# First round of the expert loop written out ahead of the tensor and scalar engine loops, and the scalar loop regrouped by round

A Trainium2 kernel in raw Bass, reviewed for correctness before it was run.

## The reference

~~~python
import math
import jax, jax.numpy as jnp
from jax import lax
import numpy as np
D_MODEL = 1024
BATCH = 1
SEQ = 512
DEPTH = 1
DEC_BATCH = 8
DEC_SEQ = 8
PAST_LEN = 1024
PAGE_SIZE = 128
MIX_WIDTH = D_MODEL
ATTN_WIDTH = MIX_WIDTH // 2
LRU_WIDTH = MIX_WIDTH - ATTN_WIDTH
N_HEADS = 4
V_DIM = ATTN_WIDTH // N_HEADS
QK_DIM = V_DIM // 2
N_LRU_BLOCKS = 8
LRU_BLOCK = LRU_WIDTH // N_LRU_BLOCKS
CONV_W = 4
LRU_C = 8.0
IN_WIDTH = 3 * ATTN_WIDTH + 2 * LRU_WIDTH
N_GROUPS = 4
EXPERTS_PER_GROUP = 8
N_EXPERTS = N_GROUPS * EXPERTS_PER_GROUP
TOP_K = 2
D_EXPERT = D_MODEL // 4
Q_BLOCK = 128
LN_EPS = 1e-5
DEEPNORM_ALPHA = (2 * DEPTH) ** 0.25
DEEPNORM_BETA = (8 * DEPTH) ** -0.25
kernel_name = 'hymba_diffattn_rglru_hmoe_step'
F32 = jnp.float32
def _layer_norm(x, g, b):
    xf = x.astype(F32)
    mu = jnp.mean(xf, axis=-1, keepdims=True)
    var = jnp.mean(jnp.square(xf - mu), axis=-1, keepdims=True)
    return ((xf - mu) * lax.rsqrt(var + LN_EPS) * g + b).astype(x.dtype)
def _split_proj(x, w_in):
    B, S, _ = x.shape
    z = x @ w_in
    q, k, v, xl, gl = jnp.split(
        z, [ATTN_WIDTH, 2 * ATTN_WIDTH, 3 * ATTN_WIDTH, 3 * ATTN_WIDTH + LRU_WIDTH], axis=-1)
    q = q.reshape(B, S, N_HEADS, 2, QK_DIM)
    k = k.reshape(B, S, N_HEADS, 2, QK_DIM)
    v = v.reshape(B, S, N_HEADS, V_DIM)
    return q, k, v, xl, gl
def _diff_lambda(lq1, lk1, lq2, lk2, lam_init):
    return (jnp.exp(jnp.sum(lq1.astype(F32) * lk1.astype(F32)))
            - jnp.exp(jnp.sum(lq2.astype(F32) * lk2.astype(F32))) + lam_init)
def _diff_weights(s, lam):
    p = jax.nn.softmax(s, axis=-1)
    return p[:, :, 0] - lam * p[:, :, 1]
def _attn_prompt(q, k, v, lam):
    B, S = q.shape[:2]
    nb = S // Q_BLOCK
    scale = QK_DIM ** -0.5
    qb = q.reshape(B, nb, Q_BLOCK, N_HEADS, 2, QK_DIM).swapaxes(0, 1)
    kpos = jnp.arange(S)
    v32 = v.astype(F32)
    def block(args):
        qi, i = args
        s = jnp.einsum('bqhmd,bkhmd->bhmqk', qi, k).astype(F32) * scale
        qpos = i * Q_BLOCK + jnp.arange(Q_BLOCK)
        mask = kpos[None, :] <= qpos[:, None]
        s = jnp.where(mask, s, -jnp.inf)
        w = _diff_weights(s, lam)
        return jnp.einsum('bhqk,bkhv->bqhv', w, v32)
    o = lax.map(block, (qb, jnp.arange(nb)))
    return o.swapaxes(0, 1).reshape(B, S, N_HEADS, V_DIM)
def _attn_sample(q, k_new, v_new, k_past, v_past, lam):
    Sd = q.shape[1]
    P = k_past.shape[1]
    scale = QK_DIM ** -0.5
    s_past = jnp.einsum('bqhmd,bkhmd->bhmqk', q, k_past).astype(F32) * scale
    s_new = jnp.einsum('bqhmd,bkhmd->bhmqk', q, k_new).astype(F32) * scale
    causal = jnp.tril(jnp.ones((Sd, Sd), dtype=bool))
    s_new = jnp.where(causal, s_new, -jnp.inf)
    w = _diff_weights(jnp.concatenate([s_past, s_new], axis=-1), lam)
    return (jnp.einsum('bhqk,bkhv->bqhv', w[..., :P], v_past.astype(F32))
            + jnp.einsum('bhqk,bkhv->bqhv', w[..., P:], v_new.astype(F32)))
def _head_rmsnorm(o, g, lam_init):
    of = o.astype(F32)
    of = of * lax.rsqrt(jnp.mean(jnp.square(of), axis=-1, keepdims=True) + LN_EPS)
    return of * g * (1.0 - lam_init)
def _causal_conv(x, buf, w, b):
    S = x.shape[1]
    xp = jnp.concatenate([buf.astype(x.dtype), x], axis=1)
    out = b + sum(w[j] * xp[:, j:j + S] for j in range(CONV_W))
    return out, xp[:, -(CONV_W - 1):]
def _linear_combine(c1, c2):
    a1, b1 = c1
    a2, b2 = c2
    return a1 * a2, a2 * b1 + b2
def _recurrent_branch(xl, gl, conv_buf, h0, conv_w, conv_b, w_a, b_a, w_x, b_x, lam_lru):
    xc, new_buf = _causal_conv(xl, conv_buf, conv_w, conv_b)
    B, S, C = xc.shape
    xb = xc.reshape(B, S, N_LRU_BLOCKS, LRU_BLOCK)
    r = jax.nn.sigmoid(jnp.einsum('bshi,hij->bshj', xb, w_a).astype(F32) + b_a).reshape(B, S, C)
    ig = jax.nn.sigmoid(jnp.einsum('bshi,hij->bshj', xb, w_x).astype(F32) + b_x).reshape(B, S, C)
    log_a = -LRU_C * r * jax.nn.softplus(-lam_lru.astype(F32))
    a = jnp.exp(log_a)
    mult = jnp.sqrt(jnp.maximum(-jnp.expm1(2.0 * log_a), 0.0))
    u = mult * ig * xc.astype(F32)
    u = u.at[:, 0].add(a[:, 0] * h0.astype(F32))
    _, h = lax.associative_scan(_linear_combine, (a, u), axis=1)
    y = h * jax.nn.gelu(gl.astype(F32))
    return y.astype(xl.dtype), h[:, -1].astype(xl.dtype), new_buf
def _merge(o_attn, y_lru, w_out):
    B, S = y_lru.shape[:2]
    cat = jnp.concatenate([o_attn.reshape(B, S, ATTN_WIDTH).astype(y_lru.dtype), y_lru], axis=-1)
    return cat @ w_out
def _hier_moe(t, wgr, bgr, wer, ber, wg, wu, wd):
    T = t.shape[0]
    glog = (t @ wgr).astype(F32) + bgr
    gprob = jax.nn.softmax(glog, axis=-1)
    gid = jnp.argmax(glog, axis=-1)
    gw = jnp.take_along_axis(gprob, gid[:, None], axis=-1)[:, 0]
    elog = ((t @ wer).astype(F32) + ber).reshape(T, N_GROUPS, EXPERTS_PER_GROUP)
    within = jnp.take_along_axis(elog, gid[:, None, None], axis=1)[:, 0]
    vals, idx = lax.top_k(within, TOP_K)
    ew = jax.nn.softmax(vals, axis=-1) * gw[:, None]
    eid = gid[:, None] * EXPERTS_PER_GROUP + idx
    comb = jnp.sum(jax.nn.one_hot(eid, N_EXPERTS, dtype=F32) * ew[..., None], axis=1)
    comb = comb.reshape(T, N_GROUPS, EXPERTS_PER_GROUP)
    y = jnp.zeros((T, t.shape[1]), F32)
    for g in range(N_GROUPS):
        sl = slice(g * EXPERTS_PER_GROUP, (g + 1) * EXPERTS_PER_GROUP)
        h = (jax.nn.silu(jnp.einsum('td,edf->tef', t, wg[sl]).astype(F32))
             * jnp.einsum('td,edf->tef', t, wu[sl]).astype(F32))
        y = y + jnp.einsum('tef,efd->td', h * comb[:, g, :, None], wd[sl].astype(F32))
    return y.astype(t.dtype)
def setup_inputs(seed: int = 0) -> dict:
    key = jax.random.key(seed)
    ks = jax.random.split(key, 32)
    n_pages = PAST_LEN // PAGE_SIZE
    n_phys = (5 * DEC_BATCH * n_pages + 3) // 4
    def nrm(k, shape, scale):
        return jax.random.normal(k, shape, F32) * scale
    x_prompt = nrm(ks[0], (BATCH, SEQ, D_MODEL), 1.0)
    x_sample = nrm(ks[1], (DEC_BATCH, DEC_SEQ, D_MODEL), 1.0)
    cache_k = nrm(ks[2], (DEPTH, n_phys, PAGE_SIZE, N_HEADS, 2 * QK_DIM), 1.0)
    cache_v = nrm(ks[3], (DEPTH, n_phys, PAGE_SIZE, N_HEADS, V_DIM), 1.0)
    state_h = nrm(ks[4], (DEPTH, DEC_BATCH, LRU_WIDTH), 0.5)
    state_conv = nrm(ks[5], (DEPTH, DEC_BATCH, CONV_W - 1, LRU_WIDTH), 1.0)
    page_table = jax.random.permutation(ks[6], n_phys)[:DEC_BATCH * n_pages].reshape(
        DEC_BATCH, n_pages).astype(jnp.int32)
    u = jax.random.uniform(ks[7], (DEPTH, LRU_WIDTH), F32, 0.9, 0.999)
    s = u ** (1.0 / LRU_C)
    lru_lambda = jnp.log(s) - jnp.log1p(-s)
    return {
        'x_prompt': x_prompt,
        'x_sample': x_sample,
        'cache_k': cache_k,
        'cache_v': cache_v,
        'state_h': state_h,
        'state_conv': state_conv,
        'page_table': page_table,
        'w_in': nrm(ks[8], (DEPTH, D_MODEL, IN_WIDTH), D_MODEL ** -0.5),
        'lambda_q1': nrm(ks[9], (DEPTH, QK_DIM), 0.1),
        'lambda_k1': nrm(ks[10], (DEPTH, QK_DIM), 0.1),
        'lambda_q2': nrm(ks[11], (DEPTH, QK_DIM), 0.1),
        'lambda_k2': nrm(ks[12], (DEPTH, QK_DIM), 0.1),
        'subln_g': 1.0 + nrm(ks[13], (DEPTH, V_DIM), 0.02),
        'conv_w': nrm(ks[14], (DEPTH, CONV_W, LRU_WIDTH), CONV_W ** -0.5),
        'conv_b': nrm(ks[15], (DEPTH, LRU_WIDTH), 0.02),
        'w_rg_a': nrm(ks[16], (DEPTH, N_LRU_BLOCKS, LRU_BLOCK, LRU_BLOCK), LRU_BLOCK ** -0.5),
        'b_rg_a': nrm(ks[17], (DEPTH, N_LRU_BLOCKS, LRU_BLOCK), 0.1),
        'w_rg_x': nrm(ks[18], (DEPTH, N_LRU_BLOCKS, LRU_BLOCK, LRU_BLOCK), LRU_BLOCK ** -0.5),
        'b_rg_x': nrm(ks[19], (DEPTH, N_LRU_BLOCKS, LRU_BLOCK), 0.1),
        'lru_lambda': lru_lambda,
        'w_out': nrm(ks[20], (DEPTH, MIX_WIDTH, D_MODEL), DEEPNORM_BETA * MIX_WIDTH ** -0.5),
        'ln1_g': 1.0 + nrm(ks[21], (DEPTH, D_MODEL), 0.02),
        'ln1_b': nrm(ks[22], (DEPTH, D_MODEL), 0.02),
        'w_group_router': nrm(ks[23], (DEPTH, D_MODEL, N_GROUPS), D_MODEL ** -0.5),
        'b_group_router': nrm(ks[24], (DEPTH, N_GROUPS), 0.01),
        'w_expert_router': nrm(ks[25], (DEPTH, D_MODEL, N_EXPERTS), D_MODEL ** -0.5),
        'b_expert_router': nrm(ks[26], (DEPTH, N_EXPERTS), 0.01),
        'w_gate_e': nrm(ks[27], (DEPTH, N_EXPERTS, D_MODEL, D_EXPERT), D_MODEL ** -0.5),
        'w_up_e': nrm(ks[28], (DEPTH, N_EXPERTS, D_MODEL, D_EXPERT), D_MODEL ** -0.5),
        'w_down_e': nrm(ks[29], (DEPTH, N_EXPERTS, D_EXPERT, D_MODEL), DEEPNORM_BETA * D_EXPERT ** -0.5),
        'ln2_g': 1.0 + nrm(ks[30], (DEPTH, D_MODEL), 0.02),
        'ln2_b': nrm(ks[31], (DEPTH, D_MODEL), 0.02),
    }
def reference(x_prompt, x_sample, cache_k, cache_v, state_h, state_conv, page_table,
              w_in, lambda_q1, lambda_k1, lambda_q2, lambda_k2, subln_g,
              conv_w, conv_b, w_rg_a, b_rg_a, w_rg_x, b_rg_x, lru_lambda, w_out,
              ln1_g, ln1_b, w_group_router, b_group_router, w_expert_router, b_expert_router,
              w_gate_e, w_up_e, w_down_e, ln2_g, ln2_b):
    xp, xs = x_prompt, x_sample
    Bp, Sp = xp.shape[:2]
    Bd, Sd = xs.shape[:2]
    past = page_table.shape[1] * PAGE_SIZE
    kp_l, vp_l, hp_l, cp_l, ks_l, vs_l, hs_l, cs_l = [], [], [], [], [], [], [], []
    for l in range(DEPTH):
        lam_init = 0.8 - 0.6 * math.exp(-0.3 * l)
        lam = _diff_lambda(lambda_q1[l], lambda_k1[l], lambda_q2[l], lambda_k2[l], lam_init)
        lru_args = (conv_w[l], conv_b[l], w_rg_a[l], b_rg_a[l], w_rg_x[l], b_rg_x[l], lru_lambda[l])
        q, k, v, xl, gl = _split_proj(xp, w_in[l])
        o = _head_rmsnorm(_attn_prompt(q, k, v, lam), subln_g[l], lam_init)
        y_lru, h_last, cbuf = _recurrent_branch(
            xl, gl, jnp.zeros((Bp, CONV_W - 1, LRU_WIDTH), xp.dtype),
            jnp.zeros((Bp, LRU_WIDTH), F32), *lru_args)
        xp = _layer_norm(DEEPNORM_ALPHA * xp + _merge(o, y_lru, w_out[l]), ln1_g[l], ln1_b[l])
        kp_l.append(k.reshape(Bp, Sp, N_HEADS, 2 * QK_DIM))
        vp_l.append(v)
        hp_l.append(h_last)
        cp_l.append(cbuf)
        q, k, v, xl, gl = _split_proj(xs, w_in[l])
        k_past = cache_k[l, page_table].reshape(Bd, past, N_HEADS, 2, QK_DIM)
        v_past = cache_v[l, page_table].reshape(Bd, past, N_HEADS, V_DIM)
        o = _head_rmsnorm(_attn_sample(q, k, v, k_past, v_past, lam), subln_g[l], lam_init)
        y_lru, h_last, cbuf = _recurrent_branch(xl, gl, state_conv[l], state_h[l], *lru_args)
        xs = _layer_norm(DEEPNORM_ALPHA * xs + _merge(o, y_lru, w_out[l]), ln1_g[l], ln1_b[l])
        ks_l.append(k.reshape(Bd, Sd, N_HEADS, 2 * QK_DIM))
        vs_l.append(v)
        hs_l.append(h_last)
        cs_l.append(cbuf)
        tok = jnp.concatenate([xp.reshape(-1, D_MODEL), xs.reshape(-1, D_MODEL)], axis=0)
        f = _hier_moe(tok, w_group_router[l], b_group_router[l], w_expert_router[l],
                      b_expert_router[l], w_gate_e[l], w_up_e[l], w_down_e[l])
        n_p = Bp * Sp
        xp = _layer_norm(DEEPNORM_ALPHA * xp + f[:n_p].reshape(xp.shape), ln2_g[l], ln2_b[l])
        xs = _layer_norm(DEEPNORM_ALPHA * xs + f[n_p:].reshape(xs.shape), ln2_g[l], ln2_b[l])
    return (xp, xs, jnp.stack(kp_l), jnp.stack(vp_l), jnp.stack(hp_l), jnp.stack(cp_l),
            jnp.stack(ks_l), jnp.stack(vs_l), jnp.stack(hs_l), jnp.stack(cs_l))
_drawn_inputs = setup_inputs
def setup_inputs(seed=0):
    import zlib
    import numpy as np
    out = dict(_drawn_inputs(seed))
    spreads = {}
    factors = {'lambda_q1': 5.547,
     'lambda_k1': 8.0,
     'lambda_k2': 22.04,
     'subln_g': 6.102,
     'b_group_router': 20.39,
     'b_expert_router': 8.0,
     'ln2_g': 7.659,
     'ln2_b': 8.009,
     'lambda_q2': 5.511}
    for name, (base, spread) in spreads.items():
        noise = np.random.default_rng([zlib.crc32(name.encode()), seed]).standard_normal(out[name].shape)
        drawn = base * np.exp(spread * noise) if base else spread * noise
        out[name] = __import__('jax').numpy.asarray(drawn.astype(out[name].dtype))
    for name, factor in factors.items():
        out[name] = (out[name] * factor).astype(out[name].dtype)
    return out
~~~

## The kernel before

This version passed the check below.

Parts that the change does not touch are left out, as marked.

~~~python
from contextlib import ExitStack
import concourse.bass as bass
from concourse import mybir
F32, I32 = mybir.dt.float32, mybir.dt.int32
ALU, ACT, AX = mybir.AluOpType, mybir.ActivationFunctionType, mybir.AxisListType
P = 128
D, SEQ, NB, SD, PAST, PAGE = 1024, 512, 8, 8, 1024, 128
NPG = PAST // PAGE
TS = NB * SD
T = SEQ + TS
NT = (T + P - 1) // P
KD = D // P
NH, W = 4, 512
IN_W = 5 * W
NBLK, BLK = 8, 64
HALF = T // 2
XSEG = SEQ + 3
SSEG = SD + 3
XLW = XSEG + NB * SSEG
NG, EPG, NE, FE = 4, 8, 32, 256
CAP = 64
RING = 3
ROUND0 = 6
ROUNDS = 9
NPAIR = RING * ROUNDS + 1
TAB0 = 2 * RING * (ROUND0 - 1)
NEXTRA = 2 * RING * ROUNDS - NE
MOREQ = 8
ALPHA, EPS, LRU_C = 2.0 ** 0.25, 1e-5, 8.0
LAM_INIT = 0.8 - 0.6
NEG = -1e30
GUW, DW = 2 * KD * FE, 2 * D
TILEW = GUW + DW
A_XT = 0
A_V = 0
A_XL = 4608
A_LRU = A_XL + 4 * XLW + 4
A_KT, A_PE, A_PT, A_TMP = 4608, 4608 + 4 * 1152, 4608 + 6 * 1152, 4608 + 7 * 1152
A_VN = 18560
A_BD = A_VN + NT * W
A_STG = A_BD + 2 * 4 * P
A_MSK = A_STG + 4 * W
A_WIN = 2 * 2 * TILEW
A_CAT = A_WIN + 2 * KD * W
A_KN = A_CAT + KD * T
A_QD = A_KN + NH * T
A_MOE = RING * 2 * TILEW
A_X1T = A_MOE
A_QZ = A_QD + NB * NH * 32
A_RT = A_X1T + KD * T
A_X = A_QZ + NH * 2 * SEQ
A_LN = A_X + NT * D
A_SM = A_LN + 2 * D
A_END = 53180
def build(nc, A, O):
    es = ExitStack()
    with es:
        def sem(name):
            return es.enter_context(nc.semaphore(name))
        arena = es.enter_context(nc.sbuf_tensor("arena", [P, A_END], F32))
        ps = es.enter_context(nc.psum_tensor("ps", [P, 8, 512], F32))
        x1_dram = nc.dram_tensor("x1_rows", (T, D), F32, kind="Internal").ap()
        y_slots = nc.dram_tensor("y_slots", (RING * ROUNDS * P, D), F32, kind="Internal").ap()
# ... lines 64 to 115 left out
        wT = [area(A_TMP + 6 * SEQ + i * SEQ, SEQ) for i in range(2)]
        assert A_TMP + 8 * SEQ <= A_VN and A_LRU + 20 * T <= A_VN
        kpages = [area(A_WIN + i * NPG * W, NPG, W) for i in range(2)]
        vpages = area(A_V, NPG, W)
# ... lines 120 to 161 left out
        L = rtemp(NT, NG + NE)
# ... lines 163 to 178 left out
        assert at + 2 * NT * (P + 2 * NPAIR) <= A_RT
        assert NE - TAB0 == 2 and RING * (ROUNDS - ROUND0) * 2 + 4 == NEXTRA
        s_x = sem("x_in"); s_win = [sem(f"w_in{i}") for i in range(2)]
        s_par = sem("params_in"); s_bdin = sem("gate_blocks_in"); s_pt = sem("page_table_in")
# ... lines 183 to 210 left out
        s_ab = sem("slot_onehots"); s_tab = sem("slot_table_psum"); s_info = sem("routing_done")
        s_wgu = [[sem(f"w_gate_up{i}_{u}") for u in range(2)] for i in range(RING)]
        s_wd = [[sem(f"w_down{i}_{u}") for u in range(2)] for i in range(RING)]
        s_gi = sem("gather_index"); s_gx = sem("rows_gathered"); s_xt = sem("rows_transposed")
        s_xa = sem("xTm_half0"); s_xd = sem("xTm_half1")
        s_gu = [sem(f"gate_up{i}") for i in range(2)]; s_sg = [sem(f"silu{i}") for i in range(2)]
        s_h = [sem(f"hidden{i}") for i in range(2)]; s_ht = [sem(f"hidden_T{i}") for i in range(2)]
        s_hc = [sem(f"hT_ready{i}") for i in range(2)]; s_y = [sem(f"down{i}") for i in range(2)]
        s_yc = [sem(f"y_copied{i}") for i in range(2)]; s_yd = [sem(f"y_stored{i}") for i in range(2)]
        s_xs = sem("x1_scaled")
        s_yg = [sem(f"y_gathered{i}") for i in range(NT)]
# ... lines 222 to 226 left out
        XL, GL, Q, K_, V_ = 3, 4, 0, 1, 2
        ORDER = [XL, GL, Q, K_, V_]
# ... lines 229 to 231 left out
        def _(sp):
# ... lines 233 to 251 left out
            pages(1, cv, vpages, s_vin)
            with sp.Fori(1, NB // 2) as jb:
                for u in range(2):
                    b = 2 * jb + u
# ... lines 256 to 265 left out
            wd = A["w_down_e"][0].rearrange("e f d -> (e f) d")
            def weights(e, slot, u):
                gate, up, down = slot * 2 * TILEW + u * TILEW, slot * 2 * TILEW + u * TILEW + GUW // 2, slot * 2 * TILEW + u * TILEW + GUW
                sp.dma_start(arena[:, gate:up], wg[bass.ds(e * D, D), :].rearrange("(p k) f -> p (k f)", p=P)).then_inc(s_wgu[slot][u], 16)
                sp.dma_start(arena[:, up:down], wu[bass.ds(e * D, D), :].rearrange("(p k) f -> p (k f)", p=P)).then_inc(s_wgu[slot][u], 16)
                sp.dma_start(area(down, 2, D), wd[bass.ds(e * FE, FE), :].rearrange("(a p) d -> p a d", p=P)).then_inc(s_wd[slot][u], 16)
            sp.wait_ge(s_cat, 1)
            sp.wait_ge(s_out, 16 * 6)
            sp.wait_ge(s_kout[0], 16 * 3)
            sp.wait_ge(s_kout[1], 16 * 2)
            for slot in range(RING):
                if slot == RING - 1:
                    sp.wait_ge(s_op, NT)
                for u in range(2):
                    weights(2 * slot + u, slot, u)
            def next_round(r, expert):
                for slot in range(RING):
                    sp.wait_ge(s_y[1], RING * r + slot - (RING - 1))
                    sp.sem_inc(s_sturn, 1)
                    for u in range(2):
                        weights(expert(slot, u), slot, u)
            with sp.Fori(1, ROUND0 - 1) as r:
                next_round(r, lambda slot, u: 2 * RING * r + 2 * slot + u)
            sp.wait_ge(s_info, 1)
            rounds = sp.value_load(info[0:1, 0:1], min_val=ROUND0, max_val=ROUNDS)
            with sp.Fori(ROUND0 - 1, rounds) as r:
                next_round(r, lambda slot, u: sp.value_load(
                    info[0:1, bass.ds(2 * RING * (r - (ROUND0 - 1)) + 2 * slot + u + 1, 1)], min_val=0, max_val=NE - 1))
            for t in range(NT):
                sp.wait_ge(s_fin, t + 1)
# ... lines 296 to 301 left out
        def _(q):
# ... lines 303 to 371 left out
            g.tensor_copy(qcur, qd[:, 0, :, :]).then_inc(s_qc, 1)
            with q.Fori(1, NB) as b:
                query(b)
            q.wait_ge(s_sqm, 1)
# ... lines 376 to 380 left out
            q.wait_ge(s_info, 1)
            rounds = q.value_load(info[0:1, 0:1], min_val=ROUND0, max_val=ROUNDS)
            pairs = q.snap(rounds * RING)
            q.wait_ge(s_x1d, 16 * NT)
            def gather(j):
# ... lines 386 to 390 left out
            gather(0)
            with q.Fori(0, pairs) as j:
                q.wait_ge(s_xt, 2 * j + 2)
                q.wait_ge(s_gx, 16 * j + 16)
                q.wait_ge(s_info, 1)
                gather(j + 1)
            q.wait_ge(s_gx, 16 * pairs + 16)
            q.wait_ge(s_fill, 16 * RING * (ROUNDS - ROUND0))
            q.wait_ge(s_yd[0], 32 * pairs)
            q.wait_ge(s_yd[1], 32 * pairs)
            q.sem_inc(s_turn, 1)
            for t in range(NT):
# ... lines 403 to 423 left out
        def _(pe):
# ... lines 425 to 500 left out
            for n, (i, h) in enumerate(steps):
# ... lines 502 to 509 left out
                pe.wait_ge(s_wc, n + 1)
                if h == 0 and i:
                    pe.wait_ge(s_oc, i)
                for kt in range(i + 1):
                    last = mm(ps[:, 6, h * P:(h + 1) * P], wT[n % 2][:, kt * P:(kt + 1) * P], vn[:, kt, h * P:(h + 1) * P],
                              start=kt == 0, stop=kt == i)
                last.then_inc(s_pvp, 1)
                if h == 1 and i:
                    o_transpose(pe, i - 1)
            o_transpose(pe, NT - 2)
# ... lines 520 to 541 left out
            def sample(jb, u, first):
                b = 2 * jb + u
                pe.wait_ge(s_kin[u], P * jb + P)
                for g in range(NPG):
                    if not (first and g < 2):
                        pe.wait_ge(s_ktc[g % 2], 4 * b + g // 2)
                    for h in range(NH):
                        last = tr(ps[:, 3 + g % 2, h * P:(h + 1) * P], kpages[u][:, g, h * P:(h + 1) * P], ident)
                    last.then_inc(s_ktp[g % 2], 1)
                pe.wait_ge(s_qc, b + 1)
                pe.wait_ge(s_ktc[0], 4 * b + 4)
                pe.wait_ge(s_ktc[1], 4 * b + 4)
                pe.wait_ge(s_exs, b)
                pe.wait_ge(s_cst, 3)
                for c in range(3):
                    for h in range(NH):
                        last = mm(ps[32 * h:32 * h + 32, c, 0:384], qcur[:, h, :], kT[:, h, c * 384:(c + 1) * 384], start=True, stop=True)
                last.then_inc(s_sc, 1)
                if not first:
                    finish(b - 1, 1 - u)
            pe.wait_ge(s_dc, 2)
            sample(0, 0, True)
            sample(0, 1, False)
            with pe.Fori(1, NB // 2) as jb:
                sample(jb, 0, False)
                sample(jb, 1, False)
            finish(NB - 1, 1)
            pe.wait_ge(s_lc, 5)
            pe.wait_ge(s_sq, 1)
            mm(ps[:, 6, 0:NB * 32], ones, oTq.rearrange("p b c -> p (b c)"), start=True, stop=True).then_inc(s_sqm, 1)
            pe.wait_ge(s_cat, 1)
            pe.wait_ge(s_wo, 16)
            def x1_transpose(t):
                pe.wait_ge(s_x1, t + 1)
                for half in range(2):
                    if t:
                        pe.wait_ge(s_x1e[half], t)
                    for kk in range(4):
                        k = 4 * half + kk
                        last = tr(ps[:, 4 + half, kk * P:kk * P + rows(t)], x[0:rows(t), t, k * P:(k + 1) * P], ident[0:rows(t), 0:rows(t)])
                    last.then_inc(s_x1t, 1)
            for t in range(NT):
                if t >= 2:
                    pe.wait_ge(s_opr, t - 1)
                for h in range(2):
                    for k in range(KD):
                        last = mm(ps[0:rows(t), 2 * (t % 2) + h, :], cat[:, k, t * P:t * P + rows(t)], wout[:, k, h * W:(h + 1) * W],
                                  start=k == 0, stop=k == KD - 1)
                last.then_inc(s_op, 1)
                if t:
                    x1_transpose(t - 1)
            x1_transpose(NT - 1)
            for h in range(2):
                pe.wait_ge(s_x1e[h], NT)
            pe.wait_ge(s_rt, 64)
            for h in range(2):
                for k in range(KD):
                    last = mm(ps[0:36, h, 0:HALF], wr[:, k, :], x1T[:, k, h * HALF:(h + 1) * HALF], start=k == 0, stop=k == KD - 1)
            last.then_inc(s_lg, 1)
            pe.wait_ge(s_lgc, 2)
            for t in range(NT):
                last = tr(ps[0:rows(t), 6, t * 36:t * 36 + 36], lgT[0:36, t * P:t * P + rows(t)], ident[0:36, 0:36])
            last.then_inc(s_lgt, 1)
            pe.wait_ge(s_oh, 1)
            mm(ps[:, 0, 0:NT * NE], tri, ohs.rearrange("p t e -> p (t e)"), start=True, stop=True)
            mm(ps[:, 1, 0:NT * NE], ones, ohs.rearrange("p t e -> p (t e)"), start=True, stop=True).then_inc(s_rk, 1)
            pe.wait_ge(s_ab, 1)
            for n in range(2 * NT):
                last = mm(ps[:, 2, 0:NPAIR], posoh[:, n, :], pairoh[:, n, :], start=n == 0, stop=n == 2 * NT - 1)
            last.then_inc(s_tab, 1)
            pe.wait_ge(s_info, 1)
            rounds = pe.value_load(info[0:1, 0:1], min_val=ROUND0, max_val=ROUNDS)
            def rows_transpose(j):
                pe.wait_ge(s_gx, 16 * j + 16)
                for half in range(2):
                    for kk in range(4):
                        k = 4 * half + kk
                        last = tr(ps[:, 2 + half, kk * P:(kk + 1) * P], xg.rearrange("p (c k) -> p k c", k=KD)[:, k, :], ident)
                    last.then_inc(s_xt, 1)
            rows_transpose(0)
            def pair(r, slot):
                j = RING * r + slot
                pe.wait_ge(s_xa, j + 1)
                pe.wait_ge(s_xd, j + 1)
                for u in range(2):
                    pe.wait_ge(s_wgu[slot][u], 32 * r + 32)
                    pe.wait_ge(s_info, 1)
                    gu = area(slot * 2 * TILEW + u * TILEW, 2, KD, FE)
                    for k in range(KD):
                        for fh in range(2):
                            last = mm(ps[fh * 64:fh * 64 + 64, u, 0:256], xTm[:, k, u * CAP:(u + 1) * CAP], gu[:, :, k, fh * P:(fh + 1) * P],
                                      start=k == 0, stop=k == KD - 1)
                    last.then_inc(s_gu[u], 1)
                def hidden_transpose(u):
                    pe.wait_ge(s_h[u], j + 1)
                    tr(ps[:, 4, u * P:(u + 1) * P], hid[u], ident).then_inc(s_ht[u], 1)
                def down(u):
                    pe.wait_ge(s_hc[u], j + 1)
                    pe.wait_ge(s_wd[slot][u], 16 * r + 16)
                    pe.wait_ge(s_yc[u], j)
                    pe.wait_ge(s_info, 1)
                    dn = area(slot * 2 * TILEW + u * TILEW + GUW, 2, D)
                    for fh in range(2):
                        for dh in range(2):
                            last = mm(ps[dh * 64:dh * 64 + 64, 5 + u, :], hT[u][:, fh * CAP:(fh + 1) * CAP], dn[:, fh, dh * W:(dh + 1) * W],
                                      start=fh == 0, stop=fh == 1)
                    last.then_inc(s_y[u], 1)
                hidden_transpose(0)
                rows_transpose(j + 1)
                down(0)
                hidden_transpose(1)
                down(1)
            with pe.Fori(0, rounds) as r:
                for slot in range(RING):
                    pair(r, slot)
        @block.scalar
        def _(act):
            a = nc.scalar
            act.wait_ge(s_zero, 1)
            for n in range(RING * ROUND0, RING * ROUNDS):
                act.dma_start(y_slots[n * P:(n + 1) * P, :], zeros).then_inc(s_fill, 16)
            act.dma_start(ptab[0:1, 0:NB * NPG], A["page_table"].rearrange("b n -> (b n)").unsqueeze(0)).then_inc(s_pt, 16)
            for n, name in enumerate(("lambda_q1", "lambda_k1", "lambda_q2", "lambda_k2")):
                act.dma_start(lamv[:, n, :], A[name][0:1, :].to_broadcast([P, BLK])).then_inc(s_ln1, 16)
            act.dma_start(g08, A["subln_g"][0].unsqueeze(1)).then_inc(s_ln1, 16)
            act.dma_start(lng, A["ln1_g"][0:1, :].to_broadcast([P, D])).then_inc(s_ln1, 16)
            act.dma_start(lnb, A["ln1_b"][0:1, :].to_broadcast([P, D])).then_inc(s_ln1, 16)
            def x_half(t, half, dst, src_sem, count, done):
                act.wait_ge(src_sem, count)
                a.copy(dst[:, 4 * half:4 * half + 4, t * P:t * P + rows(t)],
                       ps[:, 4 + half, :].rearrange("p (k c) -> p k c", k=4)[:, :, 0:rows(t)]).then_inc(done, 1)
            for t in range(NT):
                x_half(t, 1, xT, s_xtp, 2 * t + 2, s_xe[1])
            act.wait_ge(s_le, 1)
            a.activation(lex, lex, ACT.Exp).then_inc(s_lex, 1)
            unit = 4
            for m in range(4):
                act.wait_ge(s_pj, unit + m + 1)
                b = 2 * ((unit + m) % 2)
                for h in range(2):
                    a.activation(cat[:, 4 + m, h * HALF:(h + 1) * HALF], ps[:, b + h, 0:HALF], ACT.Gelu_apprx_tanh).then_inc(s_pev[(unit + m) % 2], 1)
            unit = 8
            act.wait_ge(s_prm, 1)
            for m in range(8):
                act.wait_ge(s_pj, unit + m + 1)
                b = 2 * ((unit + m) % 2)
                dst = (rg, ig)[m % 2]
                for h in range(2):
                    a.activation(dst[:, m // 2, h * HALF:(h + 1) * HALF], ps[:, b + h, 0:HALF], ACT.Sigmoid,
                                 bias=prm[:, m // 2, 5 + m % 2:6 + m % 2]).then_inc(s_pev[(unit + m) % 2], 1)
            unit = 16
            def q_unit(m):
                act.wait_ge(s_cst, 3)
                act.wait_ge(s_pj, unit + m + 1)
                b = 2 * ((unit + m) % 2)
                a.mul(qz[0:64, m, 0, 0:HALF], ps[0:64, b, 0:HALF], 0.125)
                a.mul(qz[0:64, m, 0, HALF:SEQ], ps[0:64, b + 1, 0:SEQ - HALF], 0.125)
                a.mul(qd[0:64, :, m, 0:SD], ps[0:64, b + 1, SEQ - HALF:HALF].rearrange("p (b s) -> p b s", s=SD), 0.125).then_inc(s_pev[(unit + m) % 2], 1)
            act.wait_ge(s_lam, 1)
            for n in range(2):
                act.wait_ge(s_pev[n], 16)
            for t in range(4):
                q_unit(t)
                a.activation(th[:, t, :], rg[:, t, :], ACT.Tanh, scale=cl[:, t, 0:1]).then_inc(s_th, 1)
                act.wait_ge(s_th, 2 * t + 1)
                a.activation(rg[:, t, :], rg[:, t, :], ACT.Exp, scale=cl[:, t, 0:1]).then_inc(s_th, 1)
            unit = 20
            for m in range(4):
                act.wait_ge(s_pj, unit + m + 1)
                b = 2 * ((unit + m) % 2)
                for h in range(2):
                    a.copy(kTn[:, m, h * HALF:(h + 1) * HALF], ps[:, b + h, 0:HALF]).then_inc(s_pev[(unit + m) % 2], 1)
                if m == 1:
                    act.wait_ge(s_m2, 1)
                    a.activation(th, th, ACT.Sqrt).then_inc(s_mult, 1)
            unit = 24
            for t in range(NT):
                act.wait_ge(s_cst, 3)
                act.wait_ge(s_pj, unit + t + 1)
                b = 2 * ((unit + t) % 2)
                a.copy(vn[0:rows(t), t, :], ps[0:rows(t), b, :]).then_inc(s_pev[(unit + t) % 2], 2)
            act.wait_ge(s_dc, 1)
            a.activation(sc[:, 4:6], sc[:, 0:2], ACT.Exp).then_inc(s_lexp, 1)
            for t in range(NT):
                act.wait_ge(s_kt, t + 1)
                if t >= 2:
                    act.wait_ge(s_kout[t % 2], 16 * (t // 2))
                a.copy(kstage[0:rows(t), t % 2, :], ps[0:rows(t), 4 + t % 2, :]).then_inc(s_kc, 1)
            act.wait_ge(s_endp, 1)
            a.copy(ends_out[0:36, :], ps[0:36, 6, :]).then_inc(s_endc, 1)
            steps = [(i, h) for i in range(NT - 1) for h in range(NH)]
            def exps(n):
                i, h = steps[n]
                act.wait_ge(s_mxp, n + 1)
                if n >= 2:
                    act.wait_ge(s_w, n - 1)
                for m in range(2):
                    last = a.activation(pexp[n % 2][:, m, 0:(i + 1) * P], ps[:, 2 * (n % 2) + m, 0:(i + 1) * P], ACT.Exp,
                                        bias=mx[:, n % 2, m:m + 1], accum_out=sm[:, n % 2, m:m + 1])
                last.then_inc(s_exp, 1)
            def o_out(i):
                act.wait_ge(s_ot, i + 1)
                a.activation(cat[:, 0:NH, i * P:(i + 1) * P], ps[:, 7, :].rearrange("p (h c) -> p h c", h=NH), ACT.Copy,
                             scale=g08[:, 0:1]).then_inc(s_oe, 1)
            exps(0)
            for n, (i, h) in enumerate(steps):
                if n + 1 < len(steps):
                    exps(n + 1)
                act.wait_ge(s_wt, n + 1)
                if n >= 2:
                    act.wait_ge(s_pvp, n - 1)
                a.copy(wT[n % 2][:, 0:(i + 1) * P], ps[:, 4 + n % 2, 0:(i + 1) * P]).then_inc(s_wc, 1)
                if h == 2 and i:
                    o_out(i - 1)
                if h == NH - 1:
                    act.wait_ge(s_pvp, n + 1)
                    if i:
                        act.wait_ge(s_ot, i)
                    a.copy(osb.rearrange("p h c -> p (h c)"), ps[:, 6, :]).then_inc(s_oc, 1)
            o_out(NT - 2)
            act.wait_ge(s_sp, len(steps))
            act.dma_start(wr[:, :, 0:NG], A["w_group_router"][0].rearrange("(k p) g -> p k g", p=P)).then_inc(s_rt, 16)
            act.dma_start(wr[:, :, NG:NG + NE], A["w_expert_router"][0].rearrange("(k p) g -> p k g", p=P)).then_inc(s_rt, 16)
            act.dma_start(rbias[:, 0:NG], A["b_group_router"][0:1, :].to_broadcast([P, NG])).then_inc(s_rt, 16)
            act.dma_start(rbias[:, NG:NG + NE], A["b_expert_router"][0:1, :].to_broadcast([P, NE])).then_inc(s_rt, 16)
            def probs(b):
                for grp in (0, 2):
                    act.wait_ge(s_ptp, 3 * b + grp + 1)
                    act.wait_ge(s_cst, 3)
                    k0, k1 = ((0, 4), None, (8, 9))[grp]
                    a.copy(pT[:, k0:k1, :], ps[:, 5, 0:(k1 - k0) * P].rearrange("p (k c) -> p k c", c=P)).then_inc(s_pta, 1)
            def sample(jb, u, first):
                b = 2 * jb + u
                for g in range(0, NPG, 2):
                    act.wait_ge(s_ktp[0], 4 * b + g // 2 + 1)
                    act.wait_ge(s_sc, b)
                    a.copy(kT[:, :, g * P:(g + 1) * P], ps[:, 3, :].rearrange("p (h c) -> p h c", h=NH)).then_inc(s_ktc[0], 1)
                if not first:
                    probs(b - 1)
                act.wait_ge(s_mxs, b + 1)
                act.wait_ge(s_cst, 3)
                a.activation(pes[u].rearrange("p (c k) j -> p c (k j)", c=3), ps[:, 0:3, 0:384], ACT.Exp,
                             bias=coef[:, u:u + 1], accum_out=coef[:, 2 + u:3 + u]).then_inc(s_exs, 1)
            sample(0, 0, True)
            sample(0, 1, False)
            with act.Fori(1, NB // 2) as jb:
                sample(jb, 0, False)
                sample(jb, 1, False)
            probs(NB - 1)
            def x1_half(t):
                x_half(t, 1, x1T, s_x1t, 2 * t + 2, s_x1e[1])
            for t in range(NT):
                r = rows(t)
                act.wait_ge(s_rstd, t + 1)
                act.wait_ge(s_mvn, t + 1)
                a.activation(x[0:r, t, :], x[0:r, t, :], ACT.Identity, scale=pw[0:r, t:t + 1], bias=mv[0:r, t, 0:1]).then_inc(s_nrm, 1)
                if t:
                    x1_half(t - 1)
                    act.wait_ge(s_x1, t)
                    act.dma_start(x1_dram[(t - 1) * P:t * P, :], x[:, t - 1, :]).then_inc(s_x1d, 16)
            act.wait_ge(s_x1, NT)
            act.dma_start(x1_dram[SEQ:T, :], x[0:TS, NT - 1, :]).then_inc(s_x1d, 16)
            x1_half(NT - 1)
            act.dma_start(lng, A["ln2_g"][0:1, :].to_broadcast([P, D])).then_inc(s_ln2, 16)
            act.dma_start(lnb, A["ln2_b"][0:1, :].to_broadcast([P, D])).then_inc(s_ln2, 16)
            act.wait_ge(s_lg, 1)
            for h in range(2):
                last = a.copy(lgT[0:36, h * HALF:(h + 1) * HALF], ps[0:36, h, 0:HALF])
                last.then_inc(s_lgc, 1)
            act.wait_ge(s_re, 1)
            a.activation(rexp, rexp, ACT.Exp).then_inc(s_rx, 1)
            act.wait_ge(s_info, 1)
            rounds = act.value_load(info[0:1, 0:1], min_val=ROUND0, max_val=ROUNDS)
            pairs = act.snap(rounds * RING)
            def x_rows(j):
                act.wait_ge(s_xt, 2 * j + 1)
                act.wait_ge(s_info, 1)
                a.copy(xTm[:, 0:4, :].rearrange("p k c -> p (k c)"), ps[:, 2, :]).then_inc(s_xa, 1)
            x_rows(0)
            with act.Fori(0, pairs) as j:
                for u in range(2):
                    act.wait_ge(s_gu[u], j + 1)
                    a.activation(sg[u], ps[:, u, 0:P], ACT.Silu).then_inc(s_sg[u], 1)
                x_rows(j + 1)
                for u in range(2):
                    act.wait_ge(s_y[u], j + 1)
                    act.wait_ge(s_yd[u], 32 * j)
                    a.copy(ysb[u], ps[:, 5 + u, :]).then_inc(s_yc[u], 1)
                    act.wait_ge(s_yc[u], j + 1)
                    for dh in range(2):
                        act.dma_start(y_slots[bass.ds((2 * j + u) * CAP, CAP), dh * W:(dh + 1) * W], ysb[u][dh * 64:dh * 64 + 64, :]).then_inc(s_yd[u], 16)
            for t in range(NT):
                r = rows(t)
                act.wait_ge(s_rstd2, t + 1)
                act.wait_ge(s_mvn, NT + t + 1)
                a.activation(x[0:r, t, :], x[0:r, t, :], ACT.Identity, scale=pw[0:r, t:t + 1], bias=mv[0:r, t, 0:1]).then_inc(s_nrm2, 1)
        @block.vector
        def _(dve):
            v = nc.vector
            cnt = [0]
            def link(ins):
                cnt[0] += 1
                ins.then_inc(s_ch, 1)
                dve.wait_ge(s_ch, cnt[0])
            def x_half(t, dst, src_sem, count, done):
                dve.wait_ge(src_sem, count)
                v.tensor_copy(dst[:, 0:4, t * P:t * P + rows(t)],
                              ps[:, 4, :].rearrange("p (k c) -> p k c", k=4)[:, :, 0:rows(t)]).then_inc(done, 1)
            for t in range(NT):
                x_half(t, xT, s_xtp, 2 * t + 1, s_xe[0])
            dve.wait_ge(s_rows, 1)
            v.tensor_copy(prm, ps[:, 6, 0:160].rearrange("p (t c) -> p t c", c=40)).then_inc(s_prm, 1)
            dve.wait_ge(s_prm, 1)
            dve.wait_ge(s_cst, 3)
            link(v.tensor_copy(xl[:, :, XSEG:].rearrange("p t (b c) -> p t b c", c=SSEG)[:, :, :, 0:3],
                               prm[:, :, 16:40].rearrange("p t (b j) -> p t b j", j=3)))
            y, e = cl[:, :, 0:1], cl[:, :, 1:2]
            s, s2 = cl[:, :, 2:3], cl[:, :, 3:4]
            link(v.tensor_scalar(y, prm[:, :, 7:8], -1.0, None, ALU.mult))
            link(v.tensor_tensor(e, y, prm[:, :, 7:8], ALU.min))
            v.tensor_copy(lex, e).then_inc(s_le, 1)
            for m in range(4):
                dve.wait_ge(s_pj, m + 1)
                b = 2 * (m % 2)
                v.tensor_copy(xl[:, m, 3:3 + HALF], ps[:, b, 0:HALF])
                v.tensor_copy(xl[:, m, 3 + HALF:XSEG], ps[:, b + 1, 0:SEQ - HALF]).then_inc(s_pev[m % 2], 1)
                v.tensor_copy(xl[:, m, XSEG:].rearrange("p (b c) -> p b c", c=SSEG)[:, :, 3:],
                              ps[:, b + 1, SEQ - HALF:HALF].rearrange("p (b s) -> p b s", s=SD)).then_inc(s_pev[m % 2], 1)
                dve.wait_ge(s_pev[m % 2], 2 * (m // 2) + 2)
                xs = xl[:, m, XSEG:].rearrange("p (b c) -> p b c", c=SSEG)
                op, osmp = xc[:, m, 0:SEQ], xc[:, m, SEQ:T].rearrange("p (b s) -> p b s", s=SD)
                v.tensor_scalar(op, xl[:, m, 0:SEQ], prm[:, m, 0:1], prm[:, m, 4:5], ALU.mult, ALU.add)
                link(v.tensor_scalar(osmp, xs[:, :, 0:SD], prm[:, m, 0:1], prm[:, m, 4:5], ALU.mult, ALU.add))
                for j in range(1, 4):
                    v.scalar_tensor_tensor(out=op, in0=xl[:, m, j:j + SEQ], scalar=prm[:, m, j:j + 1], in1=op, op0=ALU.mult, op1=ALU.add)
                    last = v.scalar_tensor_tensor(out=osmp, in0=xs[:, :, j:j + SD], scalar=prm[:, m, j:j + 1], in1=osmp, op0=ALU.mult, op1=ALU.add)
                    link(last)
                dve.sem_inc(s_xc, 1)
            dve.wait_ge(s_lex, 1)
            link(v.tensor_scalar(s2, lex, 2.0, None, ALU.add))
            link(v.reciprocal(s2, s2))
            link(v.tensor_tensor(s, lex, s2, ALU.mult))
            link(v.tensor_tensor(s2, s, s, ALU.mult))
            link(v.tensor_scalar(e, s2, 1.0 / 15, 1.0 / 13, ALU.mult, ALU.add))
            for n in (11, 9, 7, 5, 3, 1):
                link(v.tensor_tensor(e, e, s2, ALU.mult))
                link(v.tensor_scalar(e, e, 1.0 / n, None, ALU.add))
            link(v.tensor_tensor(e, e, s, ALU.mult))
            link(v.tensor_scalar(y, y, 0.0, -LRU_C, ALU.max, ALU.mult))
            link(v.scalar_tensor_tensor(out=y, in0=e, scalar=-2.0 * LRU_C, in1=y, op0=ALU.mult, op1=ALU.add))
            dve.sem_inc(s_lam, 1)
            dve.wait_ge(s_ln1, 16 * 7)
            link(v.tensor_tensor(lamv[:, 0, :], lamv[:, 0, :], lamv[:, 1, :], ALU.mult))
            link(v.tensor_tensor(lamv[:, 2, :], lamv[:, 2, :], lamv[:, 3, :], ALU.mult))
            link(v.tensor_reduce(sc[:, 0:1], lamv[:, 0, :], AX.X, ALU.add))
            link(v.tensor_reduce(sc[:, 1:2], lamv[:, 2, :], AX.X, ALU.add))
            link(v.tensor_scalar(g08, g08, 1.0 - LAM_INIT, None, ALU.mult))
            sel0, sel1 = sel01
            link(v.tensor_copy(iotf, ioti))
            link(v.tensor_scalar(parti, parti, SD - 1, None, ALU.bitwise_and))
            link(v.tensor_copy(partf, parti))
            link(v.tensor_scalar(bigm, iotf, partf[:, 0:1], None, ALU.is_le))
            link(v.scalar_tensor_tensor(out=bigm, in0=iotf, scalar=0.0, in1=bigm, op0=ALU.is_ge, op1=ALU.mult))
            link(v.tensor_scalar(bigm, bigm, 1.0, -NEG, ALU.subtract, ALU.mult))
            link(v.tensor_tensor(sel, sel0, sel1, ALU.add))
            link(v.tensor_reduce(sc[:, 6:7], sel0, AX.X, ALU.add))
            link(v.tensor_reduce(sc[:, 7:8], sel1, AX.X, ALU.add))
            dve.sem_inc(s_dc, 1)
            unit = 16
            for m in range(4):
                dve.wait_ge(s_pj, unit + m + 1)
                b = 2 * ((unit + m) % 2)
                v.tensor_scalar(qz[64:P, m, 1, 0:HALF], ps[64:P, b, 0:HALF], 0.125, None, ALU.mult)
                v.tensor_scalar(qz[64:P, m, 1, HALF:SEQ], ps[64:P, b + 1, 0:SEQ - HALF], 0.125, None, ALU.mult)
                v.tensor_scalar(qd[64:P, :, m, SD:2 * SD], ps[64:P, b + 1, SEQ - HALF:HALF].rearrange("p (b s) -> p b s", s=SD),
                                0.125, None, ALU.mult).then_inc(s_pev[(unit + m) % 2], 1)
            dve.wait_ge(s_th, 8)
            dve.wait_ge(s_fill, 16 * RING * (ROUNDS - ROUND0))
            link(v.tensor_scalar(hh, th, -1.0, 1.0, ALU.mult, ALU.add))
            link(v.reciprocal(hh, hh))
            link(v.scalar_tensor_tensor(out=th, in0=th, scalar=-2.0, in1=hh, op0=ALU.mult, op1=ALU.mult))
            link(v.tensor_scalar(th, th, 0.0, None, ALU.max))
            dve.sem_inc(s_m2, 1)
            link(v.tensor_tensor(ig, ig, xc, ALU.mult))
            dve.wait_ge(s_mult, 1)
            link(v.tensor_tensor(ig, ig, th, ALU.mult))
            a0 = rg[:, :, SEQ:T].rearrange("p t (b s) -> p t b s", s=SD)[:, :, :, 0]
# ... lines 929 to 979 left out
            PER = 2
# ... lines 981 to 997 left out
            def sample(jb, u, first):
# ... lines 999 to 1009 left out
                v.tensor_reduce(coef[:, u:u + 1], ps[:, 0:3, 0:384], AX.XY, ALU.max, negate=True).then_inc(s_mxs, 1)
                if not first:
                    finish(b - 1, 1 - u)
            sample(0, 0, True)
            sample(0, 1, False)
            with dve.Fori(1, NB // 2) as jb:
                sample(jb, 0, False)
                sample(jb, 1, False)
# ... lines 1018 to 1152 left out
            dve.sem_inc(s_info, 1)
            rounds = dve.value_load(info[0:1, 0:1], min_val=ROUND0, max_val=ROUNDS)
            pairs = dve.snap(rounds * RING)
            def x_rows(j):
                dve.wait_ge(s_xt, 2 * j + 2)
# ... lines 1158 to 1162 left out
            x_rows(0)
            with dve.Fori(0, pairs) as j:
                for u in range(2):
                    dve.wait_ge(s_sg[u], j + 1)
# ... lines 1167 to 1189 left out
_INS = ['x_prompt', 'x_sample', 'cache_k', 'cache_v', 'state_h', 'state_conv', 'page_table',
# ... lines 1191 to 1194 left out
_OUTS = [('y_prompt', (1, SEQ, D)), ('y_sample', (NB, SD, D)),
# ... lines 1196 to 1199 left out
def kernel(**inputs):
    import numpy as _np
    import concourse.bacc as _bacc
    from concourse import mybir as _mybir
    from concourse.bass_utils import run_bass_kernel_spmd as _run
    nc = _bacc.Bacc("TRN2", target_bir_lowering=False, num_devices=1)
    arrays, ins, outs = {}, {}, {}
    for name in _INS:
        a = _np.ascontiguousarray(inputs[name])
        arrays[f"in_{name}_dram"] = a
        ins[name] = nc.dram_tensor(f"in_{name}_dram", a.shape, _mybir.dt.from_np(a.dtype), kind="ExternalInput").ap()
    for name, shape in _OUTS:
        outs[name] = nc.dram_tensor(f"out_{name}_dram", shape, _mybir.dt.float32, kind="ExternalOutput").ap()
# ... lines 1213 to 1216 left out
~~~

## The change

The expert phase runs `rounds` rounds of `RING` slot pairs. Round 0 is now emitted as straight code with constant semaphore thresholds on the tensor and scalar engines, and the loops start at round 1. The scalar engine now loops over rounds with three pairs per trip, as the tensor engine already did, which means fewer back edges and fewer register-valued waits. Waits for zero increments are left out of the very first pair.

~~~diff
--- before.py
+++ after.py
@@ -637,9 +637,10 @@
                     tr(ps[:, 4, u * P:(u + 1) * P], hid[u], ident).then_inc(s_ht[u], 1)
                 def down(u):
                     pe.wait_ge(s_hc[u], j + 1)
                     pe.wait_ge(s_wd[slot][u], 16 * r + 16)
-                    pe.wait_ge(s_yc[u], j)
+                    if not (isinstance(j, int) and j == 0):
+                        pe.wait_ge(s_yc[u], j)
                     pe.wait_ge(s_info, 1)
                     dn = area(slot * 2 * TILEW + u * TILEW + GUW, 2, D)
                     for fh in range(2):
                         for dh in range(2):
@@ -650,9 +651,11 @@
                 rows_transpose(j + 1)
                 down(0)
                 hidden_transpose(1)
                 down(1)
-            with pe.Fori(0, rounds) as r:
+            for slot in range(RING):
+                pair(0, slot)
+            with pe.Fori(1, rounds) as r:
                 for slot in range(RING):
                     pair(r, slot)
         @block.scalar
         def _(act):
@@ -811,26 +814,32 @@
             act.wait_ge(s_re, 1)
             a.activation(rexp, rexp, ACT.Exp).then_inc(s_rx, 1)
             act.wait_ge(s_info, 1)
             rounds = act.value_load(info[0:1, 0:1], min_val=ROUND0, max_val=ROUNDS)
-            pairs = act.snap(rounds * RING)
             def x_rows(j):
                 act.wait_ge(s_xt, 2 * j + 1)
                 act.wait_ge(s_info, 1)
                 a.copy(xTm[:, 0:4, :].rearrange("p k c -> p (k c)"), ps[:, 2, :]).then_inc(s_xa, 1)
             x_rows(0)
-            with act.Fori(0, pairs) as j:
+            def pair(r, slot):
+                j = RING * r + slot
                 for u in range(2):
                     act.wait_ge(s_gu[u], j + 1)
                     a.activation(sg[u], ps[:, u, 0:P], ACT.Silu).then_inc(s_sg[u], 1)
                 x_rows(j + 1)
                 for u in range(2):
                     act.wait_ge(s_y[u], j + 1)
-                    act.wait_ge(s_yd[u], 32 * j)
+                    if not (isinstance(j, int) and j == 0):
+                        act.wait_ge(s_yd[u], 32 * j)
                     a.copy(ysb[u], ps[:, 5 + u, :]).then_inc(s_yc[u], 1)
                     act.wait_ge(s_yc[u], j + 1)
                     for dh in range(2):
                         act.dma_start(y_slots[bass.ds((2 * j + u) * CAP, CAP), dh * W:(dh + 1) * W], ysb[u][dh * 64:dh * 64 + 64, :]).then_inc(s_yd[u], 16)
+            for slot in range(RING):
+                pair(0, slot)
+            with act.Fori(1, rounds) as r:
+                for slot in range(RING):
+                    pair(r, slot)
             for t in range(NT):
                 r = rows(t)
                 act.wait_ge(s_rstd2, t + 1)
                 act.wait_ge(s_mvn, NT + t + 1)
~~~

## The check

The check is the build for the chip, then a run in the instruction-level simulator with its race detector on. The run must end, and the outputs must be finite and agree with the reference within bounds. The ways it can end:

A. it passes
B. a data race: two accesses to the same memory (SBUF, PSUM or DRAM) that nothing orders, a PSUM bank conflict among them
C. a semaphore race: a wait that different increments can meet, or an increment or clear that is not ordered with a wait and can change what the wait sees
D. deadlock or hang: instructions wait on each other for ever, whether the build finds the cycle, the simulator stops, or the run times out
E. NaN or inf turns up in an output or on the way
F. wrong values: finite, but they differ from the reference by more than the check allows
G. a read of memory that was never written or still holds another tile's data, or an access out of bounds
H. the build refuses the kernel: no space, an operand or instruction that the hardware rules do not allow, or a check of the builder such as low-precision accumulation
I. the chip stops the program with an error

## The review, before the run

**Trip counts.** `rounds` is loaded with `min_val=ROUND0, max_val=ROUNDS`, so it lies in 6..9.
- Tensor engine: `pair(0, slot)` covers j = 0, 1, 2, and `Fori(1, rounds)` covers j = 3 up to 3·rounds−1.
- Scalar engine: previously j ran over 0..3·rounds−1, and it now makes the same sequence through `j = RING * r + slot`.
- The vector and gather loops still run over `pairs = rounds * RING`. All four engines agree for every value of `rounds`. The loop has at least five trips, so an empty loop does not arise.

**Dropped waits.** `pe.wait_ge(s_yc[u], j)` and `act.wait_ge(s_yd[u], 32 * j)` are skipped only when j is the Python integer 0. Both thresholds were then zero and ordered nothing.
- For j = 1 and 2 the test fails, so the waits are `s_yc >= 1, 2` and `s_yd >= 32, 64`.
- In the loop j is an expression, so the waits are always emitted.

**PSUM banks 5 and 6.** `down(u)` of pair j writes after `s_yc[u] >= j`, meaning the copy of pair j−1 has finished. For j = 0 the earlier users of these banks are ordered by waits that stay, `s_x1e` and `s_info`.

**Banks 0 and 1.** Gate/up of pair j+1 comes after both `hidden_transpose` calls of pair j, which wait for `s_h[u] >= j + 1`. Nothing moved here.

**Banks 2 and 3 and `xTm`.** `rows_transpose(j + 1)` follows the `s_xa` and `s_xd` waits of pair j. `x_rows(j + 1)` on the scalar engine still sits between the two Silu activations and the output copies. Its `s_xt >= 2j+3` is met by the first half of that transpose, issued before `down(0)`, so no cycle appears.

**Weights.** Round 0 waits for `s_wgu >= 32` (two loads of 16) and `s_wd >= 16`. The refill of slot 0 for round 1 waits for `s_y[1] >= 3+0-2 = 1`, which is raised by pair 0's last down matmul. This matches the old flow.

**`ysb` and `y_slots`.** Each `s_yd[u]` gains 32 per pair. The copy of pair j waits for all 32·j, so no transfer from that buffer is still in flight. The store waits for `s_yc[u] >= j + 1`. The final `s_yd >= 32 * pairs` is unchanged. Round 0 stores to rows 0..383, while the zero fill starts at row 18·128 = 2304, so they do not overlap.

**Bounds.** The largest loop offset is (2·(3·8+2)+1)·64 = 3392. Adding 64 gives 3456 = `RING * ROUNDS * P`, which is exactly the end. The old loop reached the same limit.

**Builder forms.**
- `bass.ds` with a plain integer is already used by the first `weights(2 * slot + u, slot, u)` calls.
- An unsnapped loaded `rounds` as a loop end is already used on the sync engine and the tensor engine.
- A nonzero loop start with a register end exists as `Fori(ROUND0 - 1, rounds)`.
- Removing `pairs` on the scalar engine is safe, because nothing there reads it afterwards.
- Later `r = rows(t)` only rebinds a local name.

**Registers.** This place deserves the least trust. The scalar loop body now holds three pairs, with wait values j+1, 2j+3 and 32·j and two store offsets each, so roughly fifteen expressions per trip. The sync loop already carries six experts and eighteen transfers per trip, and the tensor loop has the same three-slot shape. Allocation should hold if temporaries are freed after use.

**Numerics and initialisation.** The arithmetic instructions, their operands and their order on each engine are the same as before. No new memory is read.

Chances: A 0.92, B 0.02, C 0.01, D 0.015, E 0.003, F 0.007, G 0.005, H 0.015, I 0.005.

Forecast: A

## The result

The version passed the check.

## Which parts matter

Each of these was run through the same check:

- the change without its part at lines 641 to 641 (from `pe.wait_ge(s_yc[u], j)`) of the kernel before: passed the check
- the change without its part at lines 654 to 654 (from `with pe.Fori(0, rounds) as r:`) of the kernel before: passed the check
- the change without its part at lines 828 to 828 (from `act.wait_ge(s_yd[u], 32 * j)`) of the kernel before: passed the check

## Why

**Equal work on every engine.** `rounds` lies in 6..9. Both engines emit j = 0, 1, 2 through `pair(0, slot)`, then start the loop at 1, so j = 3 to 3·rounds − 1 follow. The old scalar loop ran j from 0 to `rounds * RING` − 1, which is the same sequence. The vector and gather loops still count `pairs`. Starting the scalar loop at 0 after the written-out round would have repeated j = 0..2 on that engine. Its waits would already be met, and rows 0..383 of `y_slots` would be stored a second time from later data. That slip was not run.

**The guarded waits.** The test `isinstance(j, int) and j == 0` removes a wait only where its threshold is zero. Two runs bear on this. One restored `pe.wait_ge(s_yc[u], j)` and the other restored `act.wait_ge(s_yd[u], 32 * j)`; each passed. A wait for zero ordered nothing here and did no harm, so either form is correct.

**Reuse of `ysb`.** This is where a wider guard could have hurt. Pair 1 must still wait for `s_yd[u]` at 32, and pair 2 at 64, before the scalar engine copies over a buffer that the previous stores read. Each pair adds 2 · 16 to each `s_yd[u]`, and each wait asks for every earlier store in full. If the guard had covered all of round 0, nothing shown would keep the copies of pairs 1 and 2 behind those stores. That was not run.

**PSUM banks 5 and 6.** From pair 1 on, `down(u)` waits for `s_yc[u]` at j. The scalar engine also waits for `s_yc[u]` at j + 1 before its stores, and therefore before the next pair's Silu. The tensor-engine wait may thus be implied through the hidden activations, but the vector lines of that chain are left out. Whether dropping it for pairs 1 and 2 would break anything is not run. For pair 0, the earlier users of the banks are behind `s_x1e` and `s_info`.

**Loop shapes.** One run kept `with pe.Fori(0, rounds) as r:` while the scalar engine wrote out round 0. It passed. The two engines therefore need equal pair sequences, not equal loop structure, since the thresholds depend only on j.

**Gather and transpose.** `x_rows(j + 1)` stays between the Silu activations and the output copies. It needs `s_xt` at 2j + 3, which the first half of `rows_transpose(j + 1)` supplies before `down(0)`. The scalar engine therefore does not wait for something that the tensor engine issues only after the scalar copy.

**Bounds and the zero fill.** The largest store, at j = 26 and u = 1, starts at 53 · 64 = 3392 and ends at 3456, the size of `y_slots`. From j = 18 on, the stores fall in the zero-filled rows that start at 2304. The vector engine waits for all of `s_fill` before `dve.sem_inc(s_m2, 1)`, and the scalar engine waits for `s_m2` long before any store of `ysb`.

**What stays open.** The parts were left out one at a time; apart from the kernel before, which has none of them and passed, leaving out several together is not run, nor is the change without the scalar regrouping. The value of `rounds` in the run is not shown, so other values rest on the arithmetic above. Register use is settled only in that this build went through. No timing is shown, so whether the change helps is open.

## On a chip

The pass gives no time on a chip, so the benefit of fewer back edges and register-valued waits is open; nothing shown measures it. In each pair the two stores of one `ysb[u]` share the semaphore `s_yd[u]`, which the Trainium skill's page "DMA: Bandwidth & Descriptors" makes unsafe if a later transfer's early increments can fill an awaited count; here each wait takes the full count of all stores issued so far, as the code shows. No chip run is shown.

## The review in hindsight

The forecast was right. The step that decided it was the trip count: "All four engines agree for every value of `rounds`", together with the finding that the dropped waits had thresholds of zero while j = 1 and 2 keep theirs. The runs that restored each zero wait agree with the second point.

There is one real gap. For `y_slots` the review argued "Round 0 stores to rows 0..383, while the zero fill starts at row 18·128 = 2304, so they do not overlap." That closes the question for round 0 only. With more than six rounds, the loop stores from j = 18 on go to those very rows. What orders them is the printed chain from the `s_fill` wait on the vector engine through `s_m2` to `act.wait_ge(s_m2, 1)`. The change does not touch that chain, so the conclusion stands.

The register estimate, "roughly fifteen expressions per trip", was left as a likelihood and named as the place that deserves the least trust. The build accepted it.

## What to carry to other kernels

When the first trips of a loop are written out, count the full index sequence on every engine that shares its semaphores; the loop forms may differ, as the run with the tensor loop still starting at 0 showed. Check that a guard removes only waits whose threshold is zero: in this kernel keeping or dropping such a wait passed equally. Where several transfers share a semaphore, check that each wait still asks for the full count of every transfer issued so far, and that no further transfer on that semaphore can be issued before the wait is met.
